# A change to a kernel

A Trainium2 kernel in raw Bass. Each change is traced through the code before it is run; then its result is given, and at the end why.

## The inputs

From the reference program:

~~~python
D_MODEL = 1024
BATCH = 1
SEQ = 1024
DEPTH = 1
DEC_BATCH = 8
DEC_SEQ = 4
PAST_LEN = 8192
PAGE_SIZE = 128
SSM_D_INNER = 1536
SSM_HEAD_DIM = 64
SSM_HEADS = SSM_D_INNER // SSM_HEAD_DIM
SSM_GROUPS = 4
SSM_HEADS_PER_GROUP = SSM_HEADS // SSM_GROUPS
SSM_STATE = 128
SSM_CONV = 4
SSM_CHUNK = 128
SSM_CONV_DIM = SSM_D_INNER + 2 * SSM_GROUPS * SSM_STATE
GM_WIDTH = 512
GM_GROUPS = 4
GM_GROUP_DIM = GM_WIDTH // GM_GROUPS
GM_CHUNK = 128
IN_DIM = SSM_D_INNER + SSM_CONV_DIM + SSM_HEADS + 2 * GM_WIDTH
MEM_LEN = 256
MEM_HEADS = 4
MEM_HEAD_DIM = D_MODEL // MEM_HEADS
MOE_GROUPS = 4
MOE_EXPERTS_PER_GROUP = 4
MOE_EXPERTS = MOE_GROUPS * MOE_EXPERTS_PER_GROUP
MOE_TOP_K = 2
MOE_D_FF = 512
MOE_BLOCK = 128
NORM_EPS = 1e-6
kernel_name = 'hybrid_ssd_gmlp_hmoe_decode_step'
~~~

The reference program's inputs, by name, type and shape:

~~~text
x_prompt: float32 [1, 1024, 1024]
x_sample: float32 [8, 4, 1024]
mem_prompt: float32 [1, 256, 1024]
state_ssm: float32 [1, 8, 24, 64, 128]
state_conv: float32 [1, 8, 3, 2560]
cache_mem_k: float32 [1, 8, 256, 4, 256]
cache_mem_v: float32 [1, 8, 256, 4, 256]
norm_mix: float32 [1, 1024]
w_in: float32 [1, 1024, 5144]
conv_w: float32 [1, 4, 2560]
conv_b: float32 [1, 2560]
dt_bias: float32 [1, 24]
a_log: float32 [1, 24]
d_skip: float32 [1, 24]
ssm_norm: float32 [1, 1536]
w_a_proj: float32 [1, 1536, 1024]
gm_ln_g: float32 [1, 512]
gm_ln_b: float32 [1, 512]
gm_ws: float32 [1, 4, 128, 128]
gm_bs: float32 [1, 4, 128]
w_b_proj: float32 [1, 512, 1024]
w_gate: float32 [1, 1024, 2048]
b_gate: float32 [1, 2048]
w_out: float32 [1, 1024, 1024]
norm_mem: float32 [1, 1024]
norm_memkv: float32 [1, 1024]
w_mem_q: float32 [1, 1024, 1024]
w_mem_k: float32 [1, 1024, 1024]
w_mem_v: float32 [1, 1024, 1024]
w_mem_o: float32 [1, 1024, 1024]
norm_ffn: float32 [1, 1024]
w_router_group: float32 [1, 1024, 4]
b_router_group: float32 [1, 4]
w_router_expert: float32 [1, 1024, 16]
b_router_expert: float32 [1, 4, 4]
w_expert_gate: float32 [1, 16, 1024, 512]
w_expert_up: float32 [1, 16, 1024, 512]
w_expert_down: float32 [1, 16, 512, 1024]
norm_final: float32 [1024]
~~~

## The kernel

This version passes the check below. Parts that the changes do not touch are left out, as marked.

~~~python
from collections import namedtuple
from contextlib import ExitStack
import numpy as np
import concourse.bass as bass
import concourse.mybir as mybir
from concourse.alu_op_type import AluOpType as ALU
ACT = mybir.ActivationFunctionType
AX = mybir.AxisListType.X
F32 = mybir.dt.float32
I32 = mybir.dt.int32
U32 = mybir.dt.uint32
F32R = mybir.dt.float32r
P = 128
BANK = 512
D = 1024
SEQ = 1024
NB, LS = 8, 4
NS = NB * LS
T = SEQ + NS
# ... lines 20 to 23 left out
H, HD, G, R, N = 24, 64, 4, 6, 128
# ... lines 25 to 29 left out
XF = DI // P
# ... lines 31 to 34 left out
NG, EPG = 4, 4
NE = NG * EPG
FF = 512
FK = FF // P
# ... lines 39 to 43 left out
XR = 64
NTHR = (T - P + XR - 1) // XR
NBLK = NE + (2 * (T - P) + 2 * (XR - 1)) // XR + 1
SCALE = MD ** -0.5
BIG = 1.0e30
class Chain:
    def __init__(self, eng, sem, base=0):
        self.eng, self.sem, self.base, self.n = eng, sem, base, 0
    def done(self, ins):
        self.n += 1
        ins.then_inc(self.sem, 1)
        self.eng.wait_ge(self.sem, self.base + self.n)
def mid(ap, n):
    return ap.unsqueeze(1).to_broadcast([ap.shape[0], n, ap.shape[1]])
def last(ap, n):
    return ap.unsqueeze(2).to_broadcast([ap.shape[0], ap.shape[1], n])
# ... lines 60 to 62 left out
        self.ctx = ExitStack()
        self.names, self.sems, self.n_out = [], [], 0
    def sb(self, name, shape, dt=F32, ctx=None):
        if name in self.names:
            name = f"{name}_{len(self.names)}"
        self.names.append(name)
        return (ctx or self.ctx).enter_context(self.nc.sbuf_tensor(name, list(shape), dt))
# ... lines 70 to 81 left out
    def sem(self, name):
        s = self.nc.alloc_semaphore(name)
        self.sems.append(s)
        return s
# ... lines 86 to 107 left out
    ps = g.psum
# ... lines 109 to 138 left out
def stage_norm(g, tag, x, gain, dst, tiles, x_dram=None):
    nc, ps = g.nc, g.psum
# ... lines 141 to 143 left out
    with ExitStack() as ctx:
# ... lines 145 to 200 left out
        def _(dve):
            for t in range(tiles):
                q = t % ring
                dve.wait_ge(s_tr, t + 1)
                src = ps[:, 2 * q:2 * q + 2, :].rearrange("p b (k t) -> p (b k) t", t=P)
# ... lines 206 to 214 left out
        self.wh = g.alias("t_first_w_high", [P, 2, DK, P], parts_at)
        self.wl = g.alias("t_first_w_low", [P, 2, DK, P], parts_at + 2 * DK * P * 4)
# ... lines 217 to 220 left out
class RowsIn:
# ... lines 222 to 242 left out
        for name, at in VEC.items():
# ... lines 244 to 252 left out
    def load_x(self, sp, t):
        d, q = self.g.d, t % self.RING
        src = d["x_prompt"][0][t * P:(t + 1) * P, :] if t < NC else d["x_sample"].rearrange("b t n -> (b t) n")
# ... lines 256 to 264 left out
def stage_rows(g, first):
    nc, ps = g.nc, g.psum
# ... lines 267 to 270 left out
    TA, TB = 6, 3
    HS = 32
    with ExitStack() as ctx:
        g.sb("r_w_offset", [P, 40], ctx=ctx)
        wh = g.sb("r_w_high", [P, DK, BANK], F32R, ctx=ctx)
        wl = g.sb("r_w_low", [P, DK, BANK], F32R, ctx=ctx)
# ... lines 277 to 310 left out
        s_hh, s_hl = g.sem("r_act_high"), g.sem("r_act_low")
# ... lines 312 to 460 left out
        def _(act):
# ... lines 462 to 477 left out
            def sums_high():
                act.wait_ge(s_spare, 32)
                act.wait_ge(s_at, 1)
                src = ps[0:H, 6:8, :].rearrange("p b t -> p (b t)")
# ... lines 482 to 565 left out
        def _(dve):
# ... lines 567 to 646 left out
            def rows(c):
# ... lines 648 to 686 left out
def stage_turned(g, first, z_stored):
    nc, ps = g.nc, g.psum
    hh, hl = g.hT_high, g.hT_low
    WT, GB = 6, 7
    with ExitStack() as ctx:
        w, s_w = first.w, first.s_w
        wh = g.sb("t_w_high", [P, 2, DK, P], F32R, ctx=ctx)
        wl = g.sb("t_w_low", [P, 2, DK, P], F32R, ctx=ctx)
# ... lines 695 to 726 left out
        def _(sp):
# ... lines 728 to 735 left out
            with nc.allow_non_contiguous_dma(reason="4 x 4 corners"):
                for b in range(NB):
                    for gg in range(G):
                        src = g.d["gm_ws"][0, gg, 0:LS, 0:LS].rearrange("t s -> s t")
# ... lines 740 to 959 left out
def stage_ssd(g):
    nc, ps = g.nc, g.psum
# ... lines 962 to 964 left out
    TR, YO, RB, YD, ST, GB = 0, 1, 2, 4, 5, 6
# ... lines 966 to 970 left out
    with ExitStack() as ctx:
# ... lines 972 to 994 left out
        wh, wl = g.scan_parts
# ... lines 996 to 1173 left out
        def _(act):
# ... lines 1175 to 1183 left out
            def rows(c, gg):
# ... lines 1185 to 1199 left out
            def scale(c, gg):
# ... lines 1201 to 1348 left out
class OutFirst:
    PIECES = 4
    def __init__(self, g):
        alloc = g.nc.alloc_semaphore
        at = g.big_at
# ... lines 1354 to 1360 left out
        self.wh = [g.alias(f"v_w_high{p}", piece, OUT_PARTS_AT + p * 8192) for p in range(3)]
        self.wl = [g.alias(f"v_w_low{p}", piece, OUT_PARTS_AT + p * 8192 + 4096) for p in range(3)]
# ... lines 1363 to 1367 left out
def stage_sample_merge(g, top, query_w, query_raw, out, y_stored, gate_stored):
    nc, ps, d, c = g.nc, g.psum, g.d, NC
# ... lines 1370 to 1381 left out
    XR, BR, XG, CB, AC, TA, YO, YD = 0, 3, 4, 5, 6, 7, 4, 7
    TB, ST, BB = 0, 5, 2
    E0, D0, M0, S0, K0 = 0, XF * NB, XF * NB + H, XF * NB + H + NB, XF * NB + H + NB + R
    with ExitStack() as ctx:
        at = g.big_at
# ... lines 1387 to 1393 left out
        at = top
# ... lines 1395 to 1399 left out
        wh = g.alias("m_w_high", [P, XF, P], at)
        wl = g.alias("m_w_low", [P, XF, P], at + XF * P * 4)
# ... lines 1402 to 1584 left out
        def _(pe):
            own = g.ident[0:NS, 0:NS]
            for gg in range(G):
                rows = slice(gg * NS, (gg + 1) * NS)
# ... lines 1589 to 1965 left out
def stage_out_query(g, x, w, qT, qT_at, mem, out):
    nc, ps, d = g.nc, g.psum, g.d
# ... lines 1968 to 1971 left out
    with ExitStack() as ctx:
        wh, wls = out.wh, (out.wl, out.wl_second)
# ... lines 1974 to 1987 left out
        s_sq, s_ms, s_rs, s_xn, s_tr, s_hh, s_hl = (g.sem("v_" + n) for n in (
# ... lines 1989 to 1991 left out
        def cols(c):
            return slice(c * P, min((c + 1) * P, T))
        def rows(c):
# ... lines 1995 to 2004 left out
        def _(sp):
            def load_w(j, p):
                sp.dma_start(w[:, 2 * p:2 * p + 2, :], wv[:, 2 * p:2 * p + 2, j * BANK:(j + 1) * BANK]).then_inc(s_w[j][p], 16)
            def load_x(t):
                src = d["x_prompt"][0][t * P:(t + 1) * P, :] if t < NC else d["x_sample"].rearrange("b t n -> (b t) n")
# ... lines 2010 to 2126 left out
        def _(act):
# ... lines 2128 to 2146 left out
            def h_high(c):
                act.wait_ge(s_tr, c + 1)
                nc.scalar.activation(ah[:, :, cols(c)], turned(c), ACT.Copy).then_inc(s_hh, 1)
# ... lines 2150 to 2258 left out
        self.rows = g.alias32("km_rows", [P, MT, D], rows_at)
# ... lines 2260 to 2273 left out
def memory_programs(g, kT, vr, first, att):
    nc, ps, d = g.nc, g.psum, g.d
    wkv = [d[n][0].rearrange("(k p) n -> p k n", p=P) for n in ("w_mem_k", "w_mem_v")]
    KT, PB, RING, PW = 0, 4, 4, 4
    with ExitStack() as ctx:
        w = g.sb("k_w", [P, RING, 2, BANK], ctx=ctx)
        wh = g.sb("k_w_high", [P, 2, DK, BANK], F32R, ctx=ctx)
        wl = g.sb("k_w_low", [P, 2, DK, BANK], F32R, ctx=ctx)
# ... lines 2282 to 2300 left out
        def sync(sp):
            def load_w(i):
# ... lines 2303 to 2305 left out
                src = wkv[j // 2][:, 2 * p:2 * p + 2, (j % 2) * BANK:(j % 2 + 1) * BANK]
# ... lines 2307 to 2431 left out
        nc, ps = self.g.nc, self.g.psum
# ... lines 2433 to 2442 left out
        nc, ps = self.g.nc, self.g.psum
# ... lines 2444 to 2450 left out
def attention_programs(g, qT, kT, vr, oT, mem_o, first, memory, into):
    nc, ps, d = g.nc, g.psum, g.d
    S, PT, O, KS, SS, OS = 0, 2, 3, 4, 6, 7
    PAIRS = NC * 2
    k_in, v_in = first.k_in, first.v_in
    with ExitStack():
# ... lines 2457 to 2461 left out
        s_mx, s_ri, s_pn, s_pc, s_o, s_oc = (g.sem("b_" + x) for x in (
# ... lines 2463 to 2670 left out
class RouterFirst:
# ... lines 2672 to 2674 left out
        self.wh = g.alias("o_w_high", [P, DK, BANK], wh_at)
        self.wl = g.alias("o_w_low", [P, DK, BANK], wh_at + DK * BANK * 4)
# ... lines 2677 to 2686 left out
    def act_high(self, act, c):
        self.g.nc.scalar.activation(self.ah0[:], self.act_T[:, :, 0:P], ACT.Copy).then_inc(self.s_ah, 1)
    def act_low(self, dve, c):
        dve.wait_ge(self.s_ah, 1)
        self.g.nc.vector.tensor_tensor(self.g.R1_low[:, :, 0:P], self.act_T[:, :, 0:P], self.ah0[:].bitcast(F32),
                                       ALU.subtract).then_inc(self.s_al, 1)
def router_programs(g, act_T, w, x, m, memory, att, first, into):
    nc, ps, d = g.nc, g.psum, g.d
# ... lines 2695 to 2703 left out
    with ExitStack() as ctx:
        g.sb("o_w_offset", [P, 56], ctx=ctx)
        wh, wl = into.wh, into.wl
# ... lines 2707 to 2728 left out
        both = g.sb("o_both_picks", [P, NT + 1, NE], BF16, ctx=ctx)
# ... lines 2730 to 2736 left out
        base = g.sb("o_base", [P, NE], ctx=ctx)
# ... lines 2738 to 2783 left out
        def sync(sp):
            sp.dma_start(gr[:], g.flat["norm_ffn"].partition_broadcast(P)).then_inc(s_gr, 16)
            sp.wait_ge(s_wz, 1)
            with nc.allow_non_contiguous_dma(reason="20 columns of the routers"):
                for lo, hi, name in ((0, NG, "w_router_group"), (NG, NR, "w_router_expert")):
                    src = d[name][0].rearrange("(a p j) n -> j p a n", p=P, j=2)
                    for j in range(2):
                        sp.dma_start(wr[:, j * (DK // 2):(j + 1) * (DK // 2), lo:hi], src[j]).then_inc(s_w, 16)
            sp.dma_start(rb[:, 0:NG], g.flat["b_router_group"].partition_broadcast(P)).then_inc(s_w, 16)
            sp.dma_start(rb[:, NG:NR], g.flat["b_router_expert"].partition_broadcast(P)).then_inc(s_w, 16)
# ... lines 2794 to 2814 left out
        def gpsimd(pool):
# ... lines 2816 to 2833 left out
            nc.gpsimd.affine_select(low[:], low[:], [[1, NE], [-1, NE]], ALU.is_ge, 0.0, 0, 0).then_inc(s_c2, 1)
# ... lines 2835 to 2843 left out
            nc.gpsimd.tensor_tensor(vals, mid(tok[:], 2), inls, ALU.subtract).then_inc(s_pv, 1)
# ... lines 2845 to 2849 left out
            nc.gpsimd.tensor_tensor(ohb[:, :, 2, :], ge[:, :, 0:NCOL], last(wtl[:], NCOL), ALU.mult).then_inc(s_ohl, 1)
# ... lines 2851 to 2945 left out
        def scalar(act):
# ... lines 2947 to 2952 left out
            def act_high(c):
                nc.scalar.activation(tile(ah, c), tile(act_T, c), ACT.Copy).then_inc(s_ah, 1)
# ... lines 2955 to 2982 left out
        def vector(dve):
            ch = Chain(dve, s_v)
            tt, ts = nc.vector.tensor_tensor, nc.vector.tensor_scalar
            def act_low(c):
                dve.wait_ge(s_ah, c + 1)
                tt(tile(al, c), tile(act_T, c), tile(ah, c).bitcast(F32), ALU.subtract).then_inc(s_al, 1)
# ... lines 2989 to 3069 left out
            tt(t4[:], gl, tile4(mx[:, 0, :]), ALU.subtract).then_inc(s_v, 1)
# ... lines 3071 to 3084 left out
            tt(sc[:, 0, :], mx[:, 2, :], mx[:, 1, :], ALU.subtract).then_inc(s_x, 1)
# ... lines 3086 to 3134 left out
            tt(ge[:, :, 0:NCOL], last(blk[:], NCOL), mid(step[:, 0:NCOL], PAIRS), ALU.is_equal).then_inc(s_ge, 1)
# ... lines 3136 to 3139 left out
            tt(ohb[:, :, 0, :], ge[:, :, 0:NCOL], last(val[:], NCOL), ALU.mult).then_inc(s_oh, 1)
            tt(ohp[:, NT:PAIRS], last(inl[:, NT:PAIRS], P), mid(lane[:], NT), ALU.is_equal).then_inc(s_oh, 1)
# ... lines 3142 to 3176 left out
PC = DK * FF // 2
PIECES = 6
GU = 4
DW = PIECES - GU
def place_pieces(g):
    d = g.d
    pairs = [d[n][0].rearrange("e (a p j) n -> e p a (j n)", p=P, j=2) for n in ("w_expert_gate", "w_expert_up")]
    rows = d["w_expert_down"][0].rearrange("e (k p) n -> e p k n", p=P)
    g.pieces = g.big[:, 0:PIECES * PC].rearrange("p (q n) -> p q n", n=PC)
    g.s_piece = [g.sem(f"e_piece_loaded{i}") for i in range(PIECES)]
    def load_piece(sp, e, p):
        half = p % 2
        src = (pairs[p // 2] if p < GU else rows)[e][:, 2 * half:2 * half + 2, :]
        sp.dma_start(g.pieces[:, p, :].rearrange("p (k n) -> p k n", k=2), src).then_inc(g.s_piece[p], 16)
    g.load_piece = load_piece
FAR = 65536.0
def stage_experts(g, m):
    nc, ps, d = g.nc, g.psum, g.d
    X, GA, UP, HT, DN, SPREAD = 0, 2, 3, 4, 5, 7
    with ExitStack() as ctx:
        raw, s_w = g.pieces, g.s_piece
        g.sb("e_w_offset", [P, 56], ctx=ctx)
        wh = g.sb("e_w_high", [P, PIECES, PC], F32R, ctx=ctx)
        wl = g.sb("e_w_low", [P, PIECES, PC], F32R, ctx=ctx)
        tab = m.tab
        idx = g.sb("e_idx", [P, 1], U32, ctx=ctx)
        rows = g.sb("e_rows", [P, 1], U32, ctx=ctx)
# ... lines 3204 to 3209 left out
        hth = g.sb("e_hT_high", [P, FK, P], F32R, ctx=ctx)
        htl = g.sb("e_hT_low", [P, FK, P], F32R, ctx=ctx)
        ob = g.sb("e_out", [P, D], ctx=ctx)
        far = g.sb("e_sample_rows", [P, NBLK + 1], ctx=ctx)
        row_s = g.sb("e_sample_row", [P, NBLK + 1], U32, ctx=ctx)
# ... lines 3215 to 3224 left out
        rr, r1 = (g.sb("e_" + n, [P, D], ctx=ctx) for n in ("last_rows", "before_rows"))
        ss = g.sb("e_squares", [P, NT + 2], ctx=ctx)
        rows0, rows1, idx_s, idx_s1 = (g.sb("e_" + n, [P, 1], U32, ctx=ctx) for n in (
            "rows_last", "rows_before", "idx_sample", "idx_sample_before"))
# ... lines 3229 to 3234 stand in the diff
        s_l = [g.sem(f"e_x_loaded{i}") for i in range(NT)]
        s_dw = [g.sem(f"e_last_down_loaded{i}") for i in range(DW)]
        s_fs, s_fo = g.sem("e_y_sample_stored"), g.sem("e_y_stored")
        s_ss, s_ms, s_rs, s_y = (g.sem("e_y_" + n) for n in ("squares", "mean", "rstd", "ready"))
        s_lx, s_dg, s_rt, s_sm, s_to = (g.sem("e_" + n) for n in (
            "last_indices", "rows_diagonal", "rows_spread", "same_rows", "before_targets"))
        s_d0, s_ob0, s_ov, s_rp, s_fin, s_fss = (g.sem("e_last_" + n) for n in (
            "down_half", "before_half", "shared", "rows_ready", "sum", "sum_squares"))
        s_r1, s_r1a, s_bss = g.sem("e_before_rows_gathered"), g.sem("e_before_added"), g.sem("e_before_squares")
# ... lines 3244 to 3249 stand in the diff
        s_x = g.sem("e_x_gathered")
        s_wh, s_wl, s_dh, s_dl, s_xt, s_xh, s_xl, s_g, s_u, s_sg, s_h, s_ht, s_hh, s_hl, s_dn, s_oc, s_o, s_of = (
            g.sem("e_" + x) for x in (
# ... lines 3253 to 3258 stand in the diff
            return eng.value_load(m.start[0:1, bass.ds(e, 1)], min_val=0, max_val=NBLK)
        def more(eng, e):
            return eng.value_load(m.more[0:1, bass.ds(e, 1)], min_val=0, max_val=NBLK)
        def within(b):
            return nc.s_assert_within(b, 0, NBLK - 2, skip_runtime_bounds_check_because=(
                "an expert has one block of 128 slots and one of 64 for each 64 slots begun beyond it, NBLK - 1 in all"))
        def each_block(eng, plain, last_of, at_last):
            def expert(e, split, final):
                first, n = start(eng, e), more(eng, e)
# ... lines 3268 to 3274 stand in the diff
            at_last()
            expert(NE - 1, False, True)
        def flat(ap):
            return ap.rearrange("p b t -> p (b t)")
        def lanes(ap):
            return ap.rearrange("p b (k t) -> p (b k) t", t=P)
        def even(t):
            return t[:, :, 0:P:2]
        def spans(i):
            cols = [c for c in groups[i] if c < NC]
            return [(cols[0], cols[-1] + 1, P)] + [(NC, NT, NS)] * (NC in groups[i])
        rstds = [sum(len(spans(q)) for q in range(i + 1)) for i, q in enumerate(groups) for _ in q]
        @block.sync
        def _(sp):
            def load(e, pieces):
                for p in pieces:
                    if p < GU:
                        sp.wait_ge(s_wl, (e - 1) * GU + p + 1)
                    else:
                        sp.wait_ge(s_dl, (e - 1) * DW + p - GU + 1)
                    g.load_piece(sp, e, p)
            load(1, range(GU))
            with sp.Fori(0, NE - 2) as e:
                load(e + 2, range(GU))
                load(e + 1, range(GU, PIECES))
            down_w = d["w_expert_down"][0].rearrange("e (k p) n -> e p k n", p=P)[NE - 1]
            for i in range(DW):
                sp.wait_ge(s_wl, (NE - 1) * GU + i + 1)
                sp.dma_start(raw_l[:, i, :].rearrange("p (k n) -> p k n", n=D),
                             down_w[:, i * (FK // 2):(i + 1) * (FK // 2), :]).then_inc(s_dw[i], 16)
            sp.wait_ge(s_wl, NE * GU)
            sp.wait_ge(s_dl, (NE - 1) * DW)
            sp.dma_start(gf, g.flat["norm_final"].partition_broadcast(P)).then_inc(s_gf, 16)
# ... lines 3308 to 3317 left out
        def _(pool):
            def gather(b):
                pool.wait_ge(s_xt, b + 1)
                pool.sem_inc(s_go, 1)
                nc.gpsimd.tensor_copy(idx[:], tab[:, bass.ds(b, 1)]).then_inc(s_ix, 1)
                pool.wait_ge(s_ix, b + 1)
                pool.sem_inc(s_go, 1)
                nc.gpsimd.indirect_dma_start(
# ... lines 3326 to 3332 stand in the diff
                nc.gpsimd.indirect_dma_start(
                    out=g.res_scr, out_offset=bass.IndirectOffsetOnAxis(ap=rows[:, 0:1], axis=0),
# ... lines 3335 to 3350 stand in the diff
            pool.sem_inc(s_main, 1)
            nc.gpsimd.indirect_dma_start(
                out=rr[:], out_offset=None, in_=g.res_scr,
                in_offset=bass.IndirectOffsetOnAxis(ap=rows0[:, 0:1], axis=0)).then_inc(s_rr, 16)
            nc.gpsimd.indirect_dma_start(
                out=r1[:], out_offset=None, in_=g.res_scr,
                in_offset=bass.IndirectOffsetOnAxis(ap=rows1[:, 0:1], axis=0)).then_inc(s_r1, 16)
# ... lines 3358 to 3371 left out
            def to_prompt(i, row, src):
                nc.gpsimd.indirect_dma_start(
                    out=g.out["y_p"], out_offset=bass.IndirectOffsetOnAxis(ap=row[:, 0:1], axis=0),
                    in_=src[:], in_offset=None, bounds_check=SEQ - 1, oob_is_err=False).then_inc(s_lo[i], 16)
            def to_sample(i, row, src):
                nc.gpsimd.indirect_dma_start(
                    out=g.out["y_s"], out_offset=bass.IndirectOffsetOnAxis(ap=row[:, 0:1], axis=0),
                    in_=src[:], in_offset=None, bounds_check=NS - 1, oob_is_err=False).then_inc(s_lo[i], 16)
# ... lines 3380 to 3382 left out
            pool.wait_ge(s_oc, nb)
            pool.sem_inc(s_go, 1)
            nc.gpsimd.tensor_tensor(r1[:], r1[:], ob[:], ALU.add).then_inc(s_r1a, 1)
# ... lines 3386 to 3401 left out
            pool.sem_inc(s_go, 1)
        @block.tensor
        def _(pe):
            pe.sem_inc(s_xt, 1)
# ... lines 3406 to 3413 left out
            def product(bank, ah, al, p, kt, n, col, split, w=(wh, wl)):
                for k in range(kt):
                    half = k // (kt // 2)
                    if k % (kt // 2) == 0:
                        split(half)
# ... lines 3419 to 3424 left out
            def hidden(e, b):
                pe.wait_ge(s_xl, b + 1)
                pe.wait_ge(s_sg, b)
                product(GA, xh, xl, 0, DK, FF, 0, lambda i: pe.wait_ge(s_wl, e * GU + 1 + i)).then_inc(s_g, 1)
                pe.wait_ge(s_h, b)
                product(UP, xh, xl, 2, DK, FF, 0, lambda i: pe.wait_ge(s_wl, e * GU + 3 + i)).then_inc(s_u, 1)
                turn(b + 1)
            def hidden_split(e, b):
                pe.wait_ge(s_xl, b + 1)
                pe.wait_ge(s_sg, b)
                for bank, p, done in ((GA, 0, s_g), (UP, 2, s_u)):
                    if bank == UP:
                        pe.wait_ge(s_h, b)
                    for k in range(DK):
                        half = k // (DK // 2)
                        if k % (DK // 2) == 0:
                            pe.wait_ge(s_wl, e * GU + p + half + 1)
                        at = (k % (DK // 2)) * FF
                        parts = xhl[:, k].rearrange("p a t -> p (a t)")[:, 0:2 * P:2]
                        nc.tensor.matmul(ps[:, bank, :], parts, wh[:, p + half, at:at + BANK], start=(k == 0), stop=False)
                        mm = nc.tensor.matmul(ps[:, bank, :], parts, wl[:, p + half, at:at + BANK], start=False,
                                              stop=(k == DK - 1))
                    mm.then_inc(done, 1)
                turn(b + 1)
            def down(b):
                pe.wait_ge(s_hl, b + 1)
                pe.wait_ge(s_oc, b)
                for j in range(2):
                    mm = product(DN + j, hth, htl, 4, FK, D, j * BANK, lambda i: None)
# ... lines 3454 to 3459 stand in the diff
                mm.then_inc(s_d0 if j == 0 else s_dn, 1)
            def last_down(b):
                pe.wait_ge(s_hl, b + 1)
                pe.wait_ge(s_oc, b)
                for j in range(2):
                    last_down_half(j)
            def shared(b, j):
                if j == 0:
                    pe.wait_ge(s_ob0, 1)
                else:
                    pe.wait_ge(s_oc, b)
                nc.tensor.matmul(ps[:, X + j, :], same[:], ob[:, j * BANK:(j + 1) * BANK], start=True, stop=True).then_inc(s_ov, 1)
            def turn_h(b):
                pe.wait_ge(s_h, b + 1)
                pe.wait_ge(s_hl, b)
                for k in range(FK):
                    tr = nc.tensor.transpose(ps[:, HT, k * P:(k + 1) * P], hh[:, k * P:(k + 1) * P], g.ident[:])
                tr.then_inc(s_ht, 1)
            def others(e, first, down_of):
                n = more(pe, e)
                with pe.If(n > 0):
                    with pe.Fori(0, n) as i:
                        b = within(first + i)
                        hidden(e, b + 1)
                        down_of(b)
                        turn_h(b + 1)
# ... lines 3486 to 3491 stand in the diff
            with pe.Fori(1, NE - 1) as e:
# ... lines 3493 to 3506 stand in the diff
            nc.tensor.matmul(ps[:, SPREAD, 0:P], g.ones[:], diag[:], start=True, stop=True).then_inc(s_rt, 1)
            hidden(NE - 1, b + 1)
            down(b)
            turn_h(b + 1)
            others(NE - 1, b + 1, last_down)
            nb = within(start(pe, NE - 1) + more(pe, NE - 1))
            pe.wait_ge(s_sm, 1)
            shared(nb, 0)
            g.keep_busy(SPREAD, 6)
            pe.wait_ge(s_hl, nb + 1)
            pe.wait_ge(s_oc, nb)
# ... lines 3518 to 3521 left out
        def _(act):
            def copy_(dst, src):
                return nc.scalar.activation(dst, src, ACT.Copy)
            def turned(b):
                act.wait_ge(s_xt, b + 2)
                act.wait_ge(s_u, b)
                copy_(xh, lanes(ps[:, X:X + 2, :])).then_inc(s_xh, 1)
            def high(e, p):
                act.wait_ge(s_w[p], e * 16 + 16)
                copy_(wh[:, p, :], raw[:, p, :]).then_inc(s_wh, 1)
            def high_down(e, p):
                act.wait_ge(s_w[p], e * 16 + 16)
                copy_(wh[:, p, :], raw[:, p, :]).then_inc(s_dh, 1)
# ... lines 3535 to 3538 left out
            def silu_split(b):
                act.wait_ge(s_gs, b + 1)
                nc.scalar.activation(sg[0:XR], sg[0:XR], ACT.Silu).then_inc(s_sg, 1)
            def h_high(b):
                act.wait_ge(s_ht, b + 1)
                act.wait_ge(s_dn, b)
                copy_(hth[:].rearrange("p k t -> p (k t)"), ps[:, HT, :]).then_inc(s_hh, 1)
# ... lines 3546 to 3552 stand in the diff
                high_down(e, 5)
            def out(n):
                act.wait_ge(s_dn, n)
# ... lines 3556 to 3565 stand in the diff
            def square(i, b):
                c = order[i]
                n = rows_of(c)
                act.wait_ge(s_l[c], 16)
# ... lines 3570 to 3577 left out
            def last_squares():
                act.wait_ge(s_r1a, 1)
                act.wait_ge(s_ss, NT)
                nc.scalar.activation(junk[1], r1[:], ACT.Square, accum_out=ss[:, NT:NT + 1]).then_inc(s_bss, 1)
                act.wait_ge(s_fin, 2)
                nc.scalar.activation(junk[0], rr[:], ACT.Square, accum_out=ss[:, NT + 1:NT + 2]).then_inc(s_fss, 1)
            def last_high():
                for i in range(DW):
                    act.wait_ge(s_dw[i], 16)
                    copy_(wh_l[:, i, :], raw_l[:, i, :]).then_inc(s_dh, 1)
            def plain(e, i, b, split, final):
                if split:
                    silu_split(b)
# ... lines 3591 to 3606 stand in the diff
                    high(e + 1, 1)
# ... lines 3608 to 3614 stand in the diff
                        down_parts(e)
                    h_high(b)
                else:
                    for i in range(2):
                        square(i, b)
                    out_half(b, 0, s_d0, s_ob0)
                    out_half(b, 1, s_dn, s_oc)
                    h_high(b)
                    for i in range(2, NT):
                        square(i, b)
                    last_squares()
            act.sem_inc(s_of, 1)
# ... lines 3627 to 3631 left out
            each_block(act, plain, last_of, last_high)
        @block.vector
        def _(dve):
            def turned(b):
                dve.wait_ge(s_xh, b + 1)
                nc.vector.tensor_tensor(xl, lanes(ps[:, X:X + 2, :]), xh.bitcast(F32), ALU.subtract).then_inc(s_xl, 1)
            def low(e, p):
                dve.wait_ge(s_wh, e * GU + p + 1)
                nc.vector.tensor_tensor(wl[:, p, :], raw[:, p, :], wh[:, p, :].bitcast(F32),
                                        ALU.subtract).then_inc(s_wl, 1)
            def gated(b):
                for s in (s_gl, s_gs, s_ul, s_us):
                    dve.sem_inc(s, 1)
# ... lines 3645 to 3648 left out
            def gated_split(b):
                dve.wait_ge(s_g, b + 1)
                nc.vector.tensor_copy(sg[0:XR], ps[XR:P, GA, :]).then_inc(s_gl, 1)
                dve.wait_ge(s_gl, b + 1)
                nc.vector.tensor_tensor(sg[0:XR], sg[0:XR], ps[0:XR, GA, :], ALU.add).then_inc(s_gs, 1)
                dve.wait_ge(s_u, b + 1)
                dve.wait_ge(s_ht, b)
                nc.vector.tensor_copy(hh[0:XR], ps[XR:P, UP, :]).then_inc(s_ul, 1)
                dve.wait_ge(s_ul, b + 1)
                nc.vector.tensor_tensor(hh[0:XR], hh[0:XR], ps[0:XR, UP, :], ALU.add).then_inc(s_us, 1)
                dve.wait_ge(s_us, b + 1)
                dve.wait_ge(s_sg, b + 1)
                nc.vector.tensor_tensor(hh[0:XR], hh[0:XR], sg[0:XR], ALU.mult).then_inc(s_h, 1)
            def h_low(b):
                dve.wait_ge(s_hh, b + 1)
                nc.vector.tensor_tensor(htl[:].rearrange("p k t -> p (k t)"), ps[:, HT, :],
# ... lines 3665 to 3672 stand in the diff
                    nc.vector.tensor_tensor(wl[:, p, :], raw[:, p, :], wh[:, p, :].bitcast(F32),
                                            ALU.subtract).then_inc(s_dl, 1)
            def plain(e, i, b, split, final):
                if split:
                    gated_split(b)
                else:
                    gated(b)
                turned(b + 1)
                if not final:
                    with dve.If(i < 1):
                        down_parts(e)
# ... lines 3684 to 3697 stand in the diff
                gated(b)
                if not final:
                    turned(b + 1)
                    low(e + 1, 2)
                    low(e + 1, 3)
                if not final:
                    with dve.If(n < 1):
# ... lines 3705 to 3716 stand in the diff
                dve.wait_ge(s_sm, 2)
                nc.vector.scalar_tensor_tensor(to_p[:], both[:], FAR, row_b[:], ALU.mult, ALU.add).then_inc(s_to, 1)
                nc.vector.scalar_tensor_tensor(to_s[:], both[:], FAR, far_b[:], ALU.mult, ALU.add).then_inc(s_to, 1)
            def at_last():
                last_low()
                same_rows()
            nc.vector.tensor_scalar(far[:], m.row[:], float(SEQ), FAR, ALU.is_lt, ALU.mult).then_inc(s_far, 1)
            dve.wait_ge(s_far, 1)
            nc.vector.scalar_tensor_tensor(far[:], m.row[:], -float(SEQ), far[:], ALU.add, ALU.add).then_inc(s_far, 1)
            dve.wait_ge(s_far, 2)
            nc.vector.tensor_copy(row_s[:], far[:]).then_inc(s_far, 1)
            low(0, 0)
            low(0, 1)
# ... lines 3730 to 3735 stand in the diff
                dve.wait_ge(s_rs, rstds[i])
                nc.vector.scalar_tensor_tensor(x[c][0:n], x[c][0:n], ss[0:n, c:c + 1], gf[0:n],
                                               ALU.mult, ALU.mult).then_inc(s_y, 1)
            def rows_ready(j):
                h = slice(j * BANK, (j + 1) * BANK)
# ... lines 3741 to 3743 left out
                nc.vector.tensor_tensor(rr[:, h], rr[:, h], ps[:, X + j, :], ALU.add).then_inc(s_rp, 1)
            def summed(j, n):
                h = slice(j * BANK, (j + 1) * BANK)
                if j == 0:
                    dve.wait_ge(s_d0, n)
                else:
                    dve.wait_ge(s_dn, n)
                dve.wait_ge(s_rp, j + 1)
                nc.vector.scalar_tensor_tensor(rr[:, h], ps[:, DN + j, :], tw_l[:, 0:1], rr[:, h],
                                               ALU.mult, ALU.add).then_inc(s_fin, 1)
            each_block(dve, plain, last_of, at_last)
            blocks = start(dve, NE - 1) + more(dve, NE - 1) + 1
# ... lines 3756 to 3763 left out
            for i, t in enumerate((r1, rr)):
                dve.wait_ge(s_lrs[i], 1)
                nc.vector.scalar_tensor_tensor(t[:], t[:], ss[:, NT + i:NT + i + 1], gf, ALU.mult, ALU.mult).then_inc(s_ly[i], 1)
class Tables:
    def __init__(self, g, ctx):
        self.tab = g.sb("tab", [P, NBLK + 1], U32, ctx=ctx)
        self.row = g.sb("row", [P, NBLK + 1], ctx=ctx)
        self.tw = g.sb("tw", [P, NBLK + 2], ctx=ctx)
        self.start = g.sb("start", [P, NE], I32, ctx=ctx)
        self.more = g.sb("more", [P, NE], I32, ctx=ctx)
        self.behind = g.sb("behind", [P, NE], I32, ctx=ctx)
def build(nc, d, out, stages=99):
    g = Prog(nc, d, out, stages)
    flat = {}
# ... lines 3778 to 3781 left out
        flat[n] = a.rearrange(f"{names} -> ({names})") if len(a.shape) > 1 else a
    g.flat = flat
# ... lines 3784 to 3791 left out
        g.psum = top.enter_context(nc.psum_tensor("psum", [P, 8, BANK], F32))
        g.ident = g.sb("ident", [P, P])
# ... lines 3794 to 3925 left out
~~~

## The check

Each version is built for the chip and then run in the instruction-level simulator with its race detector on. The run must end, and the outputs must be finite and agree with the reference within bounds. A version can fail by a data race, a semaphore race, a deadlock, NaN or inf, wrong values, a read of memory that it has not written, or a refusal by the build. The simulator fills memory that was never written with NaN and refuses most reads of bytes that still belong to an earlier tile. The race detector takes semaphore waits and drains, with what follows from them, as order. Queue order serves between TensorE's matmuls and transposes, except in the row-tile case below; on another engine it does not order a compute instruction's write after an earlier compute instruction's read, whatever the distance. It also counts as data races, when nothing orders them, two engines on one PSUM bank and 32-partition quadrant, reads included; two matmuls from different row tiles of one tiling mode into one bank and quadrant; and two Pool instructions in which different Q7 cores both read or both write the same 16 partitions, the cores being counted from each operand's start partition. A wait on an engine's compute instruction covers its earlier compute instructions. Most reads of SBUF or PSUM bytes last written under another tensor's name are refused, padding included.

## Change 1, to the kernel above

~~~diff
--- before.py
+++ after.py
@@ -3229,6 +3229,10 @@
         to_p, to_s = (g.sb("e_" + n, [P, 1], U32, ctx=ctx) for n in ("before_to_prompt", "before_to_sample"))
         row_l, row_b, far_b, tw_l, tw_b, both = (g.sb("e_" + n, [P, 1], ctx=ctx) for n in (
             "row_last", "row_before", "sample_row_before", "weight_last", "weight_before", "in_both"))
+        tab_o = g.sb("e_rows_to", [P, NBLK + 1], U32, ctx=ctx)
+        work = rr[:, 0:NE * (NBLK + 1)].rearrange("p (c e) -> p c e", e=NE)
+        column, main, inner, moved, firsts, sizes = (r1[:, i * 64:(i + 1) * 64] for i in range(6))
+        moved = r1[:, 512:512 + 2 * (NBLK + 1)]
         diag = g.sb("e_rows_diagonal", [P, P], ctx=ctx)
         same = g.sb("e_same_row", [P, P], ctx=ctx)
         s_far, s_main, s_gf, s_rr = (g.sem("e_" + n) for n in ("sample_rows", "others_added", "gain_loaded", "last_rows_gathered"))
@@ -3244,6 +3248,7 @@
         s_ly, s_lo, s_lms, s_lrs = ([g.sem(f"e_{w}_{n}") for w in ("before", "last")] for n in (
             "ready", "stored", "mean", "rstd"))
         s_gl, s_gs, s_ul, s_us = (g.sem("e_" + n) for n in ("gate_low_half", "gate_summed", "up_low_half", "up_summed"))
+        s_da, s_ds = g.sem("e_out_low_half"), g.sem("e_out_summed")
         s_ix = g.sem("e_idx_ready")
         s_rw = g.sem("e_rows_ready")
         s_go = g.sem("e_waited")
@@ -3253,6 +3258,7 @@
                 "w_high", "w_low", "down_high", "down_low", "x_turned", "x_high", "x_low", "gate", "up", "silu",
                 "h", "h_turned", "h_high", "h_low", "down", "out_copied", "out_stored", "out_free"))
         block = ctx.enter_context(nc.Block("experts"))
+        MOVED = 13
         def rows_of(c):
             return P if c < NC else NS
         def start(eng, e):
@@ -3268,7 +3274,7 @@
                 with eng.If(n > 0):
                     with eng.Fori(0, n) as i:
                         plain(e, i, within(first + i), split, final)
-                last_of(e, n, within(first + n), final)
+                last_of(e, n, within(first + n), split, final)
             expert(0, False, False)
             with eng.Fori(1, NE - 1) as e:
                 expert(e, True, False)
@@ -3326,7 +3332,7 @@
                     out=xb[:], out_offset=None, in_=g.h_scr,
                     in_offset=bass.IndirectOffsetOnAxis(ap=idx[:, 0:1], axis=0)).then_inc(s_x, 16)
             def finish(b):
-                nc.gpsimd.tensor_copy(rows[:], tab[:, bass.ds(b, 1)]).then_inc(s_rw, 1)
+                nc.gpsimd.tensor_copy(rows[:], tab_o[:, bass.ds(b, 1)]).then_inc(s_rw, 1)
                 pool.wait_ge(s_rw, b + 1)
                 pool.wait_ge(s_oc, b + 1)
                 pool.sem_inc(s_go, 1)
@@ -3335,16 +3341,19 @@
                     in_=ob[:], in_offset=None, compute_op=ALU.add).then_inc(s_o, 16)
                 pool.wait_ge(s_o, b * 16 + 16)
                 pool.sem_inc(s_of, 1)
-            for b in range(3):
+            for b in range(2):
                 gather(b)
             nb = within(start(pool, NE - 1) + more(pool, NE - 1))
             before = within(nb - 1)
+            nc.gpsimd.iota(column[:, 0:NBLK + 1], [[1, NBLK + 1]], 0, 0, allow_small_or_imprecise_dtypes=True).then_inc(s_lx, 1)
             pool.wait_ge(s_far, 3)
             for dst, src, b in ((row_l, m.row, nb), (row_b, m.row, before), (far_b, far, before), (tw_l, m.tw, within(nb + 1)), (tw_b, m.tw, nb),
                                 (rows0, tab, nb), (rows1, tab, before), (idx_s, row_s, nb)):
                 nc.gpsimd.tensor_copy(dst[:], src[:, bass.ds(b, 1)]).then_inc(s_lx, 1)
-            pool.wait_ge(s_lx, 8)
+            gather(2)
+            pool.wait_ge(s_lx, 9)
             nc.gpsimd.tensor_scalar(diag[:], g.ident[:], row_l[:, 0:1], None, ALU.mult).then_inc(s_dg, 1)
+            pool.wait_ge(s_far, MOVED)
             with pool.Fori(0, before) as b:
                 gather(b + 3)
                 finish(b)
@@ -3454,6 +3463,24 @@
                     if j == 0:
                         mm.then_inc(s_d0, 1)
                 mm.then_inc(s_dn, 1)
+            def down_split(b):
+                pe.wait_ge(s_hl, b + 1)
+                pe.wait_ge(s_oc, b)
+                for j in range(2):
+                    for k in range(FK):
+                        q, at = GU + k // (FK // 2), (k % (FK // 2)) * D + j * BANK
+                        nc.tensor.matmul(ps[:, DN + j, :], hth[:, k, :], wh[:, q, at:at + BANK], start=(k == 0), stop=False)
+                        mm = nc.tensor.matmul(ps[:, DN + j, :], hth[:, k, :], wl[:, q, at:at + BANK], start=False,
+                                              stop=(k == FK - 1))
+                    if j == 0:
+                        mm.then_inc(s_d0, 1)
+                mm.then_inc(s_dn, 1)
+            def lanes_moved():
+                for src, at in ((m.row[:, 0:NBLK + 1], 0), (m.tw[:, 1:NBLK + 2], NBLK + 1)):
+                    for i in range(2):
+                        mm = nc.tensor.matmul(ps[i * XR:(i + 1) * XR, SPREAD, at:at + NBLK + 1], g.ident[:, i:P:2], src,
+                                              start=True, stop=True)
+                mm.then_inc(s_rt, 1)
             def last_down_half(j):
                 mm = product(DN + j, hth, htl, 0, FK, D, j * BANK,
                              lambda i: pe.wait_ge(s_dl, (NE - 1) * DW + 1 + i), (wh_l, wl_l))
@@ -3486,6 +3513,7 @@
             g.keep_busy(UP, 23)
             turn(0)
             g.keep_busy(UP, 6)
+            lanes_moved()
             hidden(0, 0)
             turn_h(0)
             others(0, 0, down)
@@ -3493,14 +3521,21 @@
                 behind = pe.value_load(m.behind[0:1, bass.ds(e, 1)], min_val=0, max_val=NBLK)
                 n = more(pe, e)
                 with pe.If(n > 0):
-                    with pe.Fori(0, n) as i:
+                    hidden_split(e, behind + 1)
+                    down(behind)
+                    turn_h(behind + 1)
+                with pe.If(n > 1):
+                    with pe.Fori(1, n) as i:
                         b = within(behind + i)
                         hidden_split(e, b + 1)
-                        down(b)
+                        down_split(b)
                         turn_h(b + 1)
                 b = within(behind + n)
                 hidden(e, b + 1)
-                down(b)
+                with pe.If(n > 0):
+                    down_split(b)
+                with pe.If(n < 1):
+                    down(b)
                 turn_h(b + 1)
             b = within(start(pe, NE - 2) + more(pe, NE - 2))
             pe.wait_ge(s_dg, 1)
@@ -3546,7 +3581,7 @@
             def h_high_split(b):
                 act.wait_ge(s_ht, b + 1)
                 act.wait_ge(s_dn, b)
-                copy_(even(hth), ps[:, HT, :].rearrange("p (k t) -> p k t", t=P)[:, :, 0:XR]).then_inc(s_hh, 1)
+                copy_(hth[:, :, 0:XR], ps[:, HT, :].rearrange("p (k t) -> p k t", t=P)[:, :, 0:XR]).then_inc(s_hh, 1)
             def down_parts(e):
                 act.wait_ge(s_dn, start(act, e))
                 high_down(e, 4)
@@ -3556,10 +3591,13 @@
                 act.wait_ge(s_of, n)
                 nc.scalar.activation(ob[:], flat(ps[:, DN:DN + 2, :]), ACT.Copy,
                                      scale=m.tw[:, bass.ds(n, 1)]).then_inc(s_oc, 1)
+            def out_split(n):
+                act.wait_ge(s_ds, n + 1)
+                nc.scalar.activation(ob[0:XR], ob[0:XR], ACT.Copy, scale=m.tw[0:XR, bass.ds(n, 1)]).then_inc(s_oc, 1)
             def out_half(n, j, halves, done):
                 act.wait_ge(halves, n)
                 act.wait_ge(s_of, n)
-                act.wait_ge(s_lx, 8)
+                act.wait_ge(s_lx, 9)
                 nc.scalar.activation(ob[:, j * BANK:(j + 1) * BANK], ps[:, DN + j, :], ACT.Copy,
                                      scale=tw_b[:, 0:1]).then_inc(done, 1)
             junk = (xb[:], flat(ps[:, GA:GA + 2, :]))
@@ -3591,16 +3629,21 @@
                 else:
                     silu(b)
                 turned(b + 1)
-                with act.If(b > 0):
-                    out(b)
-                if not final:
+                if split:
                     with act.If(i < 1):
+                        out(b)
                         down_parts(e)
-                if split:
                     h_high_split(b)
+                    with act.If(i > 0):
+                        out_split(b)
                 else:
+                    with act.If(b > 0):
+                        out(b)
+                    if not final:
+                        with act.If(i < 1):
+                            down_parts(e)
                     h_high(b)
-            def last_of(e, n, b, final):
+            def last_of(e, n, b, split, final):
                 silu(b)
                 if not final:
                     high(e + 1, 0)
@@ -3608,7 +3651,14 @@
                     turned(b + 1)
                     high(e + 1, 2)
                     high(e + 1, 3)
-                if not final:
+                if split:
+                    with act.If(n < 1):
+                        out(b)
+                        down_parts(e)
+                    h_high(b)
+                    with act.If(n > 0):
+                        out_split(b)
+                elif not final:
                     with act.If(b > 0):
                         out(b)
                     with act.If(n < 1):
@@ -3665,8 +3715,43 @@
                                         hth[:].bitcast(F32).rearrange("p k t -> p (k t)"), ALU.subtract).then_inc(s_hl, 1)
             def h_low_split(b):
                 dve.wait_ge(s_hh, b + 1)
-                nc.vector.tensor_tensor(even(htl), ps[:, HT, :].rearrange("p (k t) -> p k t", t=P)[:, :, 0:XR],
-                                        even(hth).bitcast(F32), ALU.subtract).then_inc(s_hl, 1)
+                nc.vector.tensor_tensor(hth[:, :, XR:P], ps[:, HT, :].rearrange("p (k t) -> p k t", t=P)[:, :, 0:XR],
+                                        hth[:, :, 0:XR].bitcast(F32), ALU.subtract).then_inc(s_hl, 1)
+            def out_summed(b):
+                dve.wait_ge(s_dn, b)
+                dve.wait_ge(s_of, b)
+                nc.vector.tensor_copy(ob[0:XR], flat(ps[XR:P, DN:DN + 2, :])).then_inc(s_da, 1)
+                dve.wait_ge(s_da, b + 1)
+                nc.vector.tensor_tensor(ob[0:XR], ob[0:XR], flat(ps[0:XR, DN:DN + 2, :]), ALU.add).then_inc(s_ds, 1)
+            def out_whole():
+                dve.sem_inc(s_da, 1)
+                dve.sem_inc(s_ds, 1)
+            def lanes_moved():
+                n = NBLK + 1
+                cols = column[:, 0:n]
+                ch = Chain(dve, s_far, 3)
+                nc.vector.tensor_copy(sizes[:, 0:NE], m.more[:])
+                ch.done(nc.vector.tensor_copy(firsts[:, 0:NE], m.start[:]))
+                ch.done(nc.vector.tensor_tensor(sizes[:, 0:NE], sizes[:, 0:NE], firsts[:, 0:NE], ALU.add))
+                dve.wait_ge(s_lx, 1)
+                ch.done(nc.vector.tensor_tensor(work, last(cols, NE), mid(sizes[:, 0:NE], n), ALU.is_equal))
+                ch.done(nc.vector.tensor_reduce(main[:, 0:n], work, AX, ALU.add))
+                ch.done(nc.vector.tensor_scalar(inner[:, 0:n], cols, firsts[:, 1:2], None, ALU.is_ge))
+                ch.done(nc.vector.scalar_tensor_tensor(inner[:, 0:n], cols, firsts[:, NE - 1:NE], inner[:, 0:n],
+                                                       ALU.is_lt, ALU.mult))
+                ch.done(nc.vector.scalar_tensor_tensor(inner[:, 0:n], main[:, 0:n], 1.0, inner[:, 0:n],
+                                                       ALU.subtract, ALU.mult))
+                dve.wait_ge(s_rt, 1)
+                for src, at in ((m.row[:, 0:n], 0), (m.tw[:, 1:n + 1], n)):
+                    op = nc.vector.tensor_tensor(moved[:, at:at + n], src, ps[:, SPREAD, at:at + n], ALU.subtract)
+                ch.done(op)
+                for at in (0, n):
+                    op = nc.vector.tensor_tensor(moved[:, at:at + n], moved[:, at:at + n], inner[:, 0:n], ALU.mult)
+                ch.done(op)
+                dve.wait_ge(s_lx, 9)
+                nc.vector.tensor_tensor(m.tw[:, 1:n + 1], m.tw[:, 1:n + 1], moved[:, n:2 * n], ALU.add)
+                ch.done(nc.vector.tensor_tensor(tab_o[:], m.row[:, 0:n], moved[:, 0:n], ALU.add))
+                assert ch.base + ch.n == MOVED
             def down_parts(e):
                 for p in range(GU, PIECES):
                     dve.wait_ge(s_dh, e * DW + p - GU + 1)
@@ -3684,14 +3769,19 @@
                     dve.wait_ge(s_dl, e * DW + DW)
                 if split:
                     h_low_split(b)
+                    with dve.If(i > 0):
+                        out_summed(b)
+                    with dve.If(i < 1):
+                        out_whole()
                 else:
                     h_low(b)
+                    out_whole()
             def last_low():
                 for i in range(DW):
                     dve.wait_ge(s_dh, (NE - 1) * DW + i + 1)
                     nc.vector.tensor_tensor(wl_l[:, i, :], raw_l[:, i, :], wh_l[:, i, :].bitcast(F32),
                                             ALU.subtract).then_inc(s_dl, 1)
-            def last_of(e, n, b, final):
+            def last_of(e, n, b, split, final):
                 if not final:
                     low(e + 1, 0)
                     low(e + 1, 1)
@@ -3705,12 +3795,19 @@
                         down_parts(e)
                     dve.wait_ge(s_dl, e * DW + DW)
                 h_low(b)
+                if split:
+                    with dve.If(n > 0):
+                        out_summed(b)
+                    with dve.If(n < 1):
+                        out_whole()
+                else:
+                    out_whole()
                 if final:
                     dve.wait_ge(s_gf, 16)
                     for i in range(2):
                         normed(i)
             def same_rows():
-                dve.wait_ge(s_rt, 1)
+                dve.wait_ge(s_rt, 2)
                 nc.vector.tensor_scalar(same[:], ps[:, SPREAD, 0:P], row_b[:, 0:1], None, ALU.is_equal).then_inc(s_sm, 1)
                 dve.wait_ge(s_sm, 1)
                 nc.vector.tensor_reduce(both[:], same[:], AX, ALU.add).then_inc(s_sm, 1)
@@ -3730,6 +3827,7 @@
             turned(0)
             low(0, 2)
             low(0, 3)
+            lanes_moved()
             def normed(i):
                 c = order[i]
                 n = rows_of(c)
~~~

### Trace

1. The diff, hunk by hunk.
- Allocations: `tab_o` [P, 48] U32. `work`, `column`, `main`, `inner`, `firsts`, `sizes` and `moved` are views of `rr` and `r1`.
- New semaphores `s_da`, `s_ds`; `MOVED = 13`; `last_of` gains `split`.
- Pool: `finish` reads `tab_o`; iota added on `s_lx` (8 becomes 9); `gather(2)` moves behind the copies; new wait `s_far >= 13`.
- PE: `down_split`, and `lanes_moved` into bank 7 (`s_rt` gains one); the middle-expert loop is peeled.
- ACT: `h_high_split` writes `hth[:, :, 0:XR]`; `out_split` is added; branches reordered.
- DVE: `h_low_split` writes `hth[:, :, XR:P]`; `out_summed`, `out_whole`, `lanes_moved`; `same_rows` waits `s_rt` 2.

2. Sizes. T = 1056, so NBLK = 16 + (1856 + 126)//64 + 1 = 16 + 30 + 1 = 47, and n = 48. `work` takes 16*48 = 768 of 1024 columns. The six views take 0:384 of `r1`, each holding at most 48 within 64; `moved` takes 512:608. In bank 7 the columns are 0:96 of 512. `m.tw[:, 1:49]` ends exactly at its 49 columns. All views fit without overlap.

3. Does the Chain reach 13? Base is 3. The `done` calls are firsts, sizes sum, is_equal, reduce, is_ge, is_lt, subtract/mult, difference, product, and `tab_o`: ten. 3 + 10 = 13. Each dependent op follows a wait on its producer; un-incremented ops precede an incremented one on the same engine, whose wait covers them.

4. Is the table arithmetic right? `main` is 1 where c = start + more, the whole block. `inner` is 1 for start[1] <= c < start[15], then (main - 1)*inner gives -1 on split blocks and 0 elsewhere. `moved` = (old - permuted)*(-1), and adding it gives the permuted value. The PE stationary `g.ident[:, i:P:2]` puts lane 2m + i at partition 64i + m, so even lanes come to 0:64. `hidden_split` also takes even columns (`[:, 0:2 * P:2]`), so the rows agree. tw column c + 1 belongs to block c, since `out(n)` scales block n - 1 by column n. Consistent.

5. Matmul legality: K = 128, M = 64, outputs starting at partitions 0 and 64, one row tile, different column tiles. `start=True` on the second source clears bits, not data, according to the Trainium skill's PSUM page, and nothing here accumulates. DVE reads bank 7 after `s_rt >= 1`, and each tensor_tensor there has one PSUM input.

6. Is bank 7 rewritten too early? The later `diag` matmul runs after PE has waited on `s_hl`, incremented by DVE after its `lanes_moved`. `same_rows` now waits 2, so the first increment cannot satisfy it.

7. Writing `m.tw` in place. Readers are the PE matmuls (`s_rt`), Pool's copies (`s_lx >= 9`), ACT `out` and `out_split`, and DVE's own `lanes_moved`. ACT's first use waits `s_dn >= 1`; PE's `down(0)` needs `s_hl >= 1`, incremented after DVE has waited for 13. Ordered. Pool copies taken before the move concern nb and nb - 1. If more[15] = 0, nb - 1 is expert 14's whole block, which does not move either.

8. Scratch against the gathers. Pool waits `s_lx` 9 and `s_far` 13 before its loop, hence before the DMAs into `rr` and `r1`. DVE's scratch reads are complete by then.

9. Startup deadlock? DVE stands at `s_lx >= 9`. Pool needs `s_far >= 3` (issued early), `gather(0)` and `gather(1)`; the latter needs `s_xt >= 2`, from `pe.sem_inc` and `turn(0)`. `gather(2)` needs `s_xt >= 3`, from `hidden(0, 0)`, but now stands behind the copies. `hidden(0, 0)` needs `low(0, 2)` and `low(0, 3)`, both issued before `lanes_moved`. Were `gather(2)` still first, no cycle would form either. It starts.

10. Middle expert, n = 2, start = s, behind = s - 1. PE: hidden s, `down(s-1)` (whole); hidden s+1, `down_split(s)`; hidden s+2, `down_split(s+1)`. ACT: i = 0 calls `out(s)`; i = 1 calls `out_split(s+1)`; `last_of` calls `out_split(s+2)`, which scales block s+1. DVE runs `out_whole`, `out_summed(s+1)`, `out_summed(s+2)`. All three agree. With n = 0: `down`, `out(b)`, `out_whole`. The next expert's first step treats the previous block as whole, which it is; expert 15 does too.

11. Down weights: `down_split` has no `s_dl` wait. DVE waits `s_dl` before `h_low_split(s)` increments `s_hl`, on which `down_split(s)` waits. Closed.

12. `hth` halves. ACT writes 0:64 after `s_dn >= b`. DVE waits `s_hh >= b+1`, so its write of 64:128 also follows the PE read of block b-1. PE then waits `s_hl`. The product gives hi*(wh+wl) in partitions 0:64 and lo*(wh+wl) in 64:128; their sum is the full product. `htl` is not read by `down_split`.

13. `ob` and banks 5, 6. DVE waits `s_dn >= b` and `s_of >= b`; the latter means finish(b-2) has ended (1 + (b-1) = b). It copies, waits `s_da >= b+1`, adds, increments `s_ds`; ACT scales and increments `s_oc`; PE's next write waits `s_oc >= b`. No two engines use one of these banks at once there.

14. Can a sequencer `sem_inc(s_ds)` overtake the tensor_tensor increment? `out_whole` at step b+1 follows `s_hh >= b+2`, incremented by ACT after `out_split(b)` had waited `s_ds >= b+1`. `s_da` is waited on by DVE itself. One increment of each per step, so the counts hold.

15. ACT cycle? `h_high_split(b)` now precedes `out_split(b)`. It needs `s_ht >= b+1`; `turn_h(b)` follows `down(b-1)`, which needs `s_oc >= b-1`, given in the previous step. `out_summed(b)` needs only `s_dn` and `s_of`. No cycle.

16. Lanes 64:128 of `ob` in a split block keep an older block's finite values, and `finish` adds all 128 rows with no `bounds_check` argument. Their targets are now the odd lanes' rows. Are those spare rows? `to_prompt` and `to_sample` drop out-of-range rows, so an empty slot must lie beyond T there, and `vals = tok - inls` points to a lane-based default. The line that sets the default is left out, as is the size of `res_scr`. The printed lines favour rows no output reads.

17. Remaining unseen facts: whether all 128 partitions of `m.start` and `m.more` are written (they are allocated [P, NE], while the scalar loads use row 0), and column 48 of `m.tw`. `far` reads all of `m.row`, so that is written. Growth is 192 bytes.

18. Weighing: no printed line shows a race, cycle or wrong count. The riskiest new access is the accumulate of stale `ob` rows 64:128, resting on spare target rows; next is the all-partition read of `m.start`. The in-place write of `m.tw` is closed by `dve.wait_ge(s_lx, 9)` and the `s_rt` wait. The forecast is a pass.

Verdict before the run: it passes the check (chance of passing: 77 in 100).

### Result

The version passed the check. It also gave the right result on a Trainium2 chip.

## Why change 1 passed

A near version failed with a data race:

~~~text
PsumBankConflict: PSUM bank conflict (core 0): DVE READ(psum) and the earlier PE WRITE(psum) both use PSUM bank 7, partitions 0-31, and nothing orders them: the earlier instruction is PE instruction #10428 and engine DVE is only synchronized with PE instructions through #10427.
Prior Instruction I-13581 :  PE Matmult wait:S[e_rows_diagonal]>=1 out=[dt.float32@psum_set+3584:[[4096, 128], [1, 128]]] in=[dt.float32@e_rows_diagonal_set:[[128, 128], [1, 128]], dt.float32@ones_set:[[128, 128], [1, 128]]] start_tensor_calc=True stop_tensor_calc=True tile_size=(128, 128) tile_position=(0, 0)  update:S[e_rows_spread]++1
[cut]
~~~

From that version to this one:

~~~diff
--- before.py
+++ after.py
@@ -3808,5 +3808,5 @@
                         normed(i)
             def same_rows():
-                dve.wait_ge(s_rt, 1)
+                dve.wait_ge(s_rt, 2)
                 nc.vector.tensor_scalar(same[:], ps[:, SPREAD, 0:P], row_b[:, 0:1], None, ALU.is_equal).then_inc(s_sm, 1)
                 dve.wait_ge(s_sm, 1)
~~~

`s_rt` now has two producers on PE. `lanes_moved` ends with `mm.then_inc(s_rt, 1)`, which orders DVE's first reads of bank 7. Later the `diag` matmul, `nc.tensor.matmul(ps[:, SPREAD, 0:P], g.ones[:], diag[:], ...)`, writes the same bank and increments `s_rt` again. Before the change the `diag` matmul was the only producer, so `dve.wait_ge(s_rt, 1)` in `same_rows` was enough.

The rule that decides the case comes from the code: a cumulative semaphore wait must count every earlier increment. `dve.wait_ge(s_rt, 2)` does, and only the `diag` matmul can supply the second one.

The near version kept the wait at 1, already met by `lanes_moved`. Its message names the pair: a DVE read and the PE matmul that waits for `e_rows_diagonal` and updates `e_rows_spread`, with DVE synchronized only through #10427 and the matmul being #10428. The bank conflict itself is the Trainium skill's rule on its PSUM page: two engines may not access one bank and quadrant together.

In the reverse direction, the `diag` matmul cannot overwrite bank 7 too early. PE has by then passed `pe.wait_ge(s_hl, b + 1)` in `down`, and DVE raises `s_hl` only after its own `lanes_moved`, whose reads were followed by chained waits.

The trace in hindsight. The forecast was right. Step 6 decided it: it traced both increments of `s_rt`, saw that `same_rows` now waits for 2, and closed early reuse of bank 7 through `s_hl`. That is the place the near version broke.

Recounted against the code: NBLK = 47 with 48 columns, ten `done` calls from base 3 to 13, and the `s_of`, `s_da` and `s_ds` values of steps 13 and 14. 

Step 16 rested on left-out lines for the targets of empty slots, and step 17 on unseen writes of `m.start`, `m.more` and column 48 of `m.tw`. The pass settles these doubts for the inputs tested. Step 18 ranked the stale `ob` rows as riskiest rather than the `s_rt` count.

To carry over. When a change adds an earlier increment to a semaphore that already guards a reused PSUM bank, recount every later wait on it. Check too that the bank's second write is ordered after the first use's reads.
